# A change to a kernel

A Trainium2 kernel in raw Bass. Each change is traced through the code before it is run; then its result is given, and at the end why.

## The inputs

From the reference program:

~~~python
D_MODEL = 1024
BATCH = 1
SEQ = 256
DEPTH = 2
GRID_W = 64
CTX_LEN = 256
EPS = 1e-6
ROPE_THETA = 10000.0
Q_BLOCK = 128
FOURIER_WIDTH = D_MODEL // 4
FOURIER_GROUPS = 4
FOURIER_GROUP_DIM = FOURIER_WIDTH // FOURIER_GROUPS
DIFF_WIDTH = D_MODEL - FOURIER_WIDTH
DIFF_HEAD_DIM = 64
DIFF_V_DIM = 2 * DIFF_HEAD_DIM
DIFF_HEADS = DIFF_WIDTH // DIFF_V_DIM
IN_WIDTH_EVEN = 3 * DIFF_WIDTH + FOURIER_WIDTH
ATTN_SCALE = DIFF_HEAD_DIM ** -0.5
LAMBDA_STD = 0.1
CONV_WIDTH = 31
D_FF = -(-8 * D_MODEL // (3 * 256)) * 256
N_A_LAYERS = DEPTH // 2
N_B_LAYERS = DEPTH - N_A_LAYERS
D_RNN = D_MODEL
RG_HEADS = 4
RG_BLOCK = D_RNN // RG_HEADS
CONV_W = 4
RG_C = 8.0
HEAD_DIM = 128
N_HEADS = D_MODEL // HEAD_DIM
D_ATT = N_HEADS * HEAD_DIM
MOBA_BLOCK = 256
MOBA_TOPK = 3
Q_CHUNK = 16
NEG_INF = -1e30
_drawn_inputs = setup_inputs
def setup_inputs(seed=0):
    out = dict(first_inputs(seed))
    for name, value in second_inputs(seed + 1).items():
        if name != "x":
            out[name + "_2"] = value
    return out
def setup_inputs(seed=0):
    import zlib
    import numpy as np
    out = dict(_drawn_inputs(seed))
    spreads = {}
    factors = {'ev_lambda_q2': 8.0,
     'od_pw1_b': 8.0,
     'od_dw_b': 6.042,
     'od_ln_g': 3.55,
     'od_ln_b': 7.726,
     'od_pw2_b': 5.187,
     'norm_g_2': 5.685,
     'rg_conv_b_2': 7.574,
     'rg_b_a_2': 8.0,
     'rg_b_x_2': 8.0,
     'kv_norm_g_2': 8.0,
     'kv_mod_b_2': 8.0,
     'final_norm_g_2': 2.795}
    for name, (base, spread) in spreads.items():
        noise = np.random.default_rng([zlib.crc32(name.encode()), seed]).standard_normal(out[name].shape)
        drawn = base * np.exp(spread * noise) if base else spread * noise
        out[name] = jnp.asarray(drawn.astype(out[name].dtype))
    for name, factor in factors.items():
        out[name] = (out[name] * factor).astype(out[name].dtype)
    return out
~~~

## The kernel

This version passes the check below. Parts that the changes do not touch are left out, as marked.

~~~python
from contextlib import ExitStack
import concourse.bass as bass
from concourse import mybir
F32 = mybir.dt.float32
R32 = mybir.dt.float32r
BF16 = mybir.dt.bfloat16
ALU = mybir.AluOpType
ACT = mybir.ActivationFunctionType
AX_X = mybir.AxisListType.X
P = 128
D = 1024
KT = D // P
S = 256
NT = S // P
EPS = 1e-6
# ... lines 16 to 27 left out
N_SPLIT = 3
N_ALAND = 2
ADA0 = 8
def landing(u):
    return u + ADA0 // 2 if u < 2 else u + ADA0
# ... lines 33 to 38 stand in the diff
GATES = {0: "out", 3: "ffn0", 6: "pw2", 9: "ffn1", 12: "rg_out", 17: "att_out"}
ROW_ONLY = (0, 3, 9, 17)
SPREADS = ["out", "ffn0", "pw2", "pw2b", "ffn1", "rg_out", "att_out"]
BIASES_IN = {0: 1, 3: 4, 6: 4, 9: 5, 12: 7, 17: 7}
LOADS = ["out", "ffn0", "pw2b", "pw2", "ffn1", "rg_out", "att_out"]
# ... lines 44 to 51 left out
STAGES = [("in", 10), ("out", 4), ("ffn0", 3 * FCH), ("pw1", 8), ("pw2", 4), ("ffn1", 3 * FCH),
          ("rg_in", 8), ("rg_out", 4), ("kv", 8), ("att_in", 8), ("att_out", 4)]
# ... lines 54 to 74 left out
PLACE = _places()
# ... lines 76 to 86 left out
for _g, _rows in enumerate(ROW_GROUPS):
    _r = 0
    for _name, _count in _rows:
        COL[_name] = _g * P + _r
# ... lines 91 to 97 stand in the diff
LN_DVE_HI = (2, 5, 8, 11, 14)
STEPS = [("n_x", {**FIRST_HALF, "tr": KT, "full": 4, "hi": 4, "lo": 4}),
         ("n_ctx", {**FIRST_HALF, "tr": KT, "act_full": 4, "hi": 4, "lo": 4}),
         ("n_x2", {"tr": KT, "full": 4, "hi": 4, "lo": 4}), ("n_ctx2", {"tr": KT, "act_full": 4, "hi": 4, "lo": 4}),
         ("sub", {"ss": 12, "ms": 2, "rstd": 2, "xn": 2 * NT, "tr": 2 * HEADS, "full": HEADS, "hi": HEADS, "lo": HEADS}),
# ... lines 103 to 109 stand in the diff
STEPS_BEFORE = {}
_seen = {}
for _stage, _adds in STEPS:
    for _kind, _count in _adds.items():
        STEPS_BEFORE[_kind, _stage] = _seen.get(_kind, 0)
        _seen[_kind] = _seen.get(_kind, 0) + _count
ADDS = dict(STEPS)
# ... lines 117 to 126 left out
def at(base, i=None, step=0):
    return base if i is None else i * step + base
def build(nc, t_in, out):
    with ExitStack() as ctx:
        sems = {}
        def sem(name):
            if name not in sems:
                sems[name] = ctx.enter_context(nc.semaphore(name))
            return sems[name]
        def seen(kind, stage, n):
            return sem(kind), STEPS_BEFORE[kind, stage] + n
# ... lines 138 to 153 left out
        xn = place("xn", [P, NT, D], S1)
# ... lines 155 to 181 left out
        ss = small("ss", [P, 12])
        ms = small("ms", [P, 12])
        rstd = small("rstd", [P, 12])
        neg_half = small("neg_half", [P, 12])
        lam_tmp = small("lam_tmp", [P, 8])
        last_std = small("last_std", [P, NT])
# ... lines 188 to 257 left out
        bias_gate = place("bias_gate", [P, D], BIG + 34 * KB)
# ... lines 259 to 281 left out
        sq_half = place("sq_half", [P, 2, 512], BIG + 13 * KB)
# ... lines 283 to 309 left out
        def _(sp):
# ... lines 311 to 391 left out
            load_dense("rg_out", t_in["rg_w_out_2"][0], D)
# ... lines 393 to 395 left out
            pieces = [(0, slice(0, D)), (1, slice(0, D // 2)), (1, slice(D // 2, D))]
            for n, (t, cols) in enumerate(pieces):
                sp.wait_ge(sem("result"), n + 1)
                sp.dma_start(out[0, t * P:(t + 1) * P, cols], xn[:, t, cols]).then_inc(sem("stored"), 16)
            sp.wait_ge(sem("stored"), 16 * len(pieces))
        @block.gpsimd
        def _(pool):
# ... lines 403 to 406 left out
            pool.memset(eps_col[:, :], EPS).then_inc(sem("filled"), 1)
            pool.wait_ge(sem("filled"), 3)
            def pow_half(stage, n):
                pool.wait_ge(*seen("ms", stage, 1))
                pool.tensor_tensor(rstd[:, 0:n], ms[:, 0:n], neg_half[:, 0:n], ALU.pow).then_inc(sem("rstd"), 1)
            def pow_heads(part, a, b):
                pool.wait_ge(*seen("ms", "sub", part))
# ... lines 414 to 420 stand in the diff
                    a = 4 * q + j
                    if a >= N_ALAND:
                        pool.wait_ge(s_step, at(2 * (a - N_ALAND) + 2, i, 8))
                    pool.dma_start(a_land[j % 2][:, :].rearrange("p (k n) -> p k n", k=2),
# ... lines 425 to 483 left out
            pool.wait_ge(*seen("lo", "sub", HEADS))
# ... lines 485 to 508 left out
            pool.wait_ge(*seen("ss", "n_pw1", 2 * NT))
            pool.dma_start(waves[:, :, :], t_in["k_waves"].rearrange("(t p) n -> p t n", p=P)).then_inc(sem("conv_in"), 16)
            pool.dma_start(back[:, :, :], t_in["k_back"].rearrange("c p n -> p c n")).then_inc(sem("conv_in"), 16)
            pool.wait_ge(*seen("lo", "n_pw1", NT * KT))
            load_gate("pw2b", bias_rows)
            pool.wait_ge(sem("gate_in"), gate_landed("pw2b"))
            for n in range(2 * NT):
                t, cols = n // 2, slice(512 * (n % 2), 512 * (n % 2) + 512)
# ... lines 517 to 526 left out
            load_row("final_g", bias_gate, "final_g_in")
            load_job(11, mod[0], D, range(2))
            pool.wait_ge(sem("xres"), 12)
            load_gate("ffn1", gate)
            pool.wait_ge(s_used, BASE["ffn1"] + 1)
            load_bias(12, mod_b[0:1, 2 * D:3 * D])
            load_bias(17, mod_b[1:2, 2 * D:3 * D])
# ... lines 534 to 545 stand in the diff
            pool.memset(ru_pad[:, :, 0:RG_CONV - 1], 0.0).then_inc(sem("ru_zero"), 1)
            for n, name in enumerate(("rg_w_a_2", "rg_w_x_2")):
                pool.wait_ge(s_step, 8 * 16 - 2 + 2 * n)
                pool.dma_start(rg_w[n][:, :, :, :], t_in[name][0].rearrange("h (k p) j -> p h k j", p=P)).then_inc(sem(f"rg_w{n}"), 16)
# ... lines 550 to 553 left out
            load_gate("rg_out", gate)
            pool.wait_ge(sem("rg_gates"), len(RG_GROUPS))
            load_job(16, mod[1], D, range(2))
            pow_tiles("n_kv")
# ... lines 558 to 565 left out
        def _(act):
# ... lines 567 to 574 left out
            def job_copy(q, i=None, kept=None):
# ... lines 576 to 583 left out
                if i is not None:
                    act.activation(kept_rows[:, bass.ds(i * 256, 256)], COLS[:, 256:512], ACT.Copy).then_inc(sem("rows_kept"), 1)
                if kept is not None:
                    act.activation(kept_rows[:, kept * 256:kept * 256 + 256], COLS[:, 256:512], ACT.Copy).then_inc(sem("rows_kept"), 1)
                act.activation(rows_of(q)[:, :], src[:, 256:512], ACT.Copy).then_inc(s_rows, 1)
            def norm_square(stage, src, junk):
                for t in range(NT):
                    act.activation(junk[:, t, :], src[:, t, :], ACT.Square,
                                   accum_out=ss[:, t:t + 1]).then_inc(sem("ss"), 1)
            def half_squares(stage, residual_steps, ns=range(2 * NT), tiles_first=False):
                for n in ns:
                    t, c = (n // 2, n % 2) if tiles_first else (n % 2, n // 2)
                    act.wait_ge(sem("xres"), residual_steps + n + 1)
                    if n >= 2:
# ... lines 598 to 604 stand in the diff
                    act.wait_ge(*seen("full", stage, first + n + 1))
                    act.activation(hi[:, k, :], full[:, k, :], ACT.Copy).then_inc(sem("hi"), 1)
            def split_half(u, h):
                n = landing(u)
# ... lines 609 to 611 left out
                cols = slice(UNIT // 2 * h, UNIT // 2 * h + UNIT // 2)
# ... lines 613 to 617 left out
            def tile_hi(stage, full, hi, shift, banks, unit, residual_steps=None):
                def upper(t, k):
                    cols = slice(t * P, t * P + P)
                    act.wait_ge(*seen("tr", stage, KT * t + 8))
                    act.activation(full[:, k, cols], bank[banks[t][1]][:, P * (k - 4):P * (k - 4) + P], ACT.Identity,
                                   scale=a_col[:, k:k + 1], bias=mc(shift, k, 1)).then_inc(sem("act_full"), 1)
                for t in range(NT):
                    cols = slice(t * P, t * P + P)
# ... lines 626 to 630 left out
                    for k in range(KT):
                        if (t, k) == (0, 6) and residual_steps is not None:
                            half_squares(stage, residual_steps, (3,))
                        act.wait_ge(*(seen("full", stage, 4 * t + k + 1) if k < 4 else seen("act_full", stage, 4 * t + k - 3)))
                        act.activation(hi[:, k, cols], full[:, k, cols], ACT.Copy).then_inc(sem("hi"), 1)
# ... lines 636 to 668 left out
            norm_square("n_x", x, xn)
# ... lines 670 to 673 left out
            def x_hi(stage, ks):
                for n, k in enumerate(ks):
                    act.wait_ge(*seen("full", stage, n + 1))
                    act.activation(xT_hi[:, k, :], xfull[:, k, :], ACT.Copy).then_inc(sem("hi"), 1)
            def ctx_operand(stage, ks):
                for n, k in enumerate(ks):
                    act.wait_ge(*seen("tr", stage, 4 * (n // 2) + 4))
                    act.activation(ctx_full[:, k, :], bank[4 + n // 2][:, 256 * (k % 2):256 * (k % 2) + 256], ACT.Identity,
                                   scale=b_col[:, k:k + 1], bias=mcol_ctx[:, k:k + 1]).then_inc(sem("act_full"), 1)
                for n, k in enumerate(ks):
                    act.wait_ge(*seen("act_full", stage, n + 1))
                    act.activation(ctxT_hi[:, k, :], ctx_full[:, k, :], ACT.Copy).then_inc(sem("hi"), 1)
# ... lines 686 to 689 left out
            act.wait_ge(*seen("rstd", "n_x", 1))
# ... lines 691 to 728 left out
            act.activation(sp_c[:, 1, :], sp_c[:, 0, :], ACT.Exp, scale=-1.0).then_inc(sem("sp_exp"), 1)
# ... lines 730 to 749 left out
            def exps(n):
                for c in range(2):
# ... lines 752 to 754 left out
                    act.activation(prob[:, n % 2, c, :], bank[2 * (n % 2) + c][:, :], ACT.Exp, scale=0.125,
                                   bias=nb[:, n % 2, c:c + 1], accum_out=esum[:, n % 2, c:c + 1]).then_inc(sem("d_exp"), 1)
            def head_out(n):
# ... lines 758 to 760 left out
                act.activation(o, bank[o_bank(n)][:, 0:P], ACT.Copy, scale=rsum[:, n % 4, 0:1]).then_inc(sem("d_o"), 1)
                if n >= 2:
                    act.wait_ge(*seen("ss", "sub", n - 1))
                act.wait_ge(sem("d_o"), n + 1)
                act.activation(sq_junk[:, n % 2, :], o, ACT.Square,
                               accum_out=ss[:, n:n + 1]).then_inc(sem("ss"), 1)
# ... lines 767 to 769 left out
            def late_value(src, t, ready):
                act.wait_ge(*ready)
# ... lines 772 to 800 left out
            head_out(len(ITS) - 1)
            job_copy(2)
            full_hi("sub", o_full, xT_hi, range(4, HEADS), 4)
            act.wait_ge(sem("four_y"), 1)
            for f in range(2):
# ... lines 806 to 812 stand in the diff
                    split_hi(BASE[stage] + 2)
                split_hi(BASE[stage] + 3)
                split_hi(BASE[stage] + 4)
                if stage == "out":
                    half_squares(after, residual_steps, (0, 1, 2))
# ... lines 818 to 831 left out
            def ffn(layer, loops, first_job):
# ... lines 833 to 836 left out
                def silu_tile(t, ready):
                    act.wait_ge(*ready)
# ... lines 839 to 884 left out
                after = ("n_pw1", "n_rg")[layer]
# ... lines 886 to 906 left out
            act.activation(rln[:, 0:1], eps_col[:, 0:1], ACT.Sqrt)
            act.wait_ge(sem("ln_mean_mm"), 1)
            act.activation(mean[:, :], bank[4][:, 0:S], ACT.Copy, scale=1.0 / D).then_inc(sem("ln_mean"), 1)
            for k in range(KT):
                act.wait_ge(sem("ln_xc"), k + 1)
                act.activation(csq[:, k, :], conv[:, k, :], ACT.Square).then_inc(sem("ln_sq"), 1)
            act.wait_ge(sem("ln_var_mm"), 1)
            act.wait_ge(sem("filled"), 5)
            act.activation(rln[:, :], bank[5][:, 0:S], ACT.Sqrt, scale=1.0 / D, bias=eps_col[:, 0:1]).then_inc(sem("ln_std"), 1)
            for n in range(NT * KT):
                k, cols = n % KT, slice(n // KT * P, n // KT * P + P)
                act.wait_ge(sem("ln_norm"), n + 1)
                act.activation(xfull[:, k, cols], csq[:, k, cols], ACT.Silu, scale=pc("od_ln_g", k),
                               bias=pc("od_ln_b", k)).then_inc(sem("full"), 1)
                if n not in LN_DVE_HI:
                    act.wait_ge(*seen("full", "ln", n + 1))
                    act.activation(xT_hi[:, k, cols], xfull[:, k, cols], ACT.Copy).then_inc(sem("hi"), 1)
            dense_out("pw2", "n_ffn1", 8)
            ffn(1, 5, 10)
            tile_hi("n_rg", xfull, xT_hi, V_MOD0, AFTER_FFN, BASE["rg_in"] + 2, 12)
# ... lines 927 to 939 left out
            def rg_sigmoids(g):
# ... lines 941 to 950 left out
                if n == 0:
                    act.wait_ge(sem("rg_conv"), RG_CONV * 4 * (h // 2 + 1))
                    for k in (2 * h, 2 * h + 1):
                        act.wait_ge(sem("rg_sig"), rg_sigs(0, k))
                        act.activation(b_seq[:, k, :], r_gate[:, k, :], ACT.Tanh, scale=sp_c[:, 7, k:k + 1]).then_inc(sem("rg_th"), 1)
# ... lines 956 to 971 left out
            for k in range(KT):
                act.wait_ge(sem("rg_th"), k + 1)
                act.activation(r_gate[:, k, :], r_gate[:, k, :], ACT.Exp, scale=sp_c[:, 7, k:k + 1]).then_inc(sem("rg_a"), 1)
# ... lines 975 to 981 left out
            for k in range(KT):
                act.wait_ge(sem("rg_m"), k + 1)
                act.activation(b_seq[:, k, :], b_seq[:, k, :], ACT.Sqrt, scale=-0.25).then_inc(sem("rg_sqrt"), 1)
# ... lines 985 to 990 left out
            for k in range(4, KT):
                act.wait_ge(*seen("full", "rg", k + 1))
                act.activation(xT_hi[:, k, :], y_full[:, k, :], ACT.Copy).then_inc(sem("hi"), 1)
            dense_out("rg_out", "n_kv", 16)
            tile_hi("n_kv", kv_full, xT_hi, V_KV, AFTER_DENSE, BASE["kv"] + 2, 16)
# ... lines 996 to 1044 left out
            def gate_tanh(c, t):
# ... lines 1046 to 1049 left out
                act.activation(a_tok[:, t, :], ag[:, t, 512 * (c - 2):512 * (c - 2) + 512], ACT.Tanh,
                               scale=0.5).then_inc(sem("ag_tanh"), 1)
            def out_hi(m):
                act.wait_ge(*seen("tr", "ao", 4 * m + 4 if m < 2 else 11 + m))
                src, hi, _ = turned_out(m)
                act.activation(hi, src, ACT.Copy).then_inc(sem("hi"), 1)
# ... lines 1056 to 1083 left out
            act.activation(last_std[:, 0:1], eps_col[:, 0:1], ACT.Sqrt)
# ... lines 1085 to 1089 left out
        def _(dve):
            count = [0]
            def link(ins):
                count[0] += 1
                ins.then_inc(sem("dve_chain"), 1)
                dve.wait_ge(sem("dve_chain"), count[0])
# ... lines 1096 to 1118 left out
            def job_cols(q, i=None):
                v = JOBS[q]
                dve.wait_ge(s_red, at(cols_upto(q), i, 1))
                if i is None:
# ... lines 1123 to 1129 left out
            def norm_stats(stage, src, dst, n=NT, width=D):
                dve.wait_ge(*seen("ss", stage, n))
                dve.tensor_scalar(ms[:, 0:n], ss[:, 0:n], 1.0 / width, EPS, ALU.mult, ALU.add).then_inc(sem("ms"), 1)
                dve.wait_ge(*seen("rstd", stage, 1))
                if dst is not None:
                    for t in range(NT):
                        dve.tensor_scalar(dst[:, t, :], src[:, t, :], rstd[:, t:t + 1], None, ALU.mult).then_inc(sem("xn"), 1)
            def mod_cols(g, v_scale):
                link(dve.scalar_tensor_tensor(out=a_col[:, :], in0=mc(v_scale), scalar=1.0, in1=g, op0=ALU.add, op1=ALU.mult))
            def full_lo(stage, full, hi, lo, banks, a, b, ks=range(KT), turns=2 * KT, whole=False, first=0):
                if whole:
                    dve.wait_ge(*seen("tr", stage, turns))
                def low(n):
                    dve.wait_ge(*seen("hi", stage, first + n + 1))
                    dve.tensor_tensor(lo[:, ks[n], :], full[:, ks[n], :], hi[:, ks[n], :].bitcast(F32),
                                      ALU.subtract).then_inc(sem("lo"), 1)
                for n, k in enumerate(ks):
                    if not whole and k % 2 == 0:
                        dve.wait_ge(*seen("tr", stage, 2 * k + 4))
                    src = banks[k // 2][:, 256 * (k % 2):256 * (k % 2) + 256]
                    if b is None:
                        ins = dve.tensor_scalar(full[:, k, :], src, a(k), None, ALU.mult)
                    else:
                        ins = dve.tensor_scalar(full[:, k, :], src, a(k), b(k), ALU.mult, ALU.add)
                    ins.then_inc(sem("full"), 1)
# ... lines 1155 to 1158 left out
            def residual(c, t, b, wait):
                cols = slice(512 * c, 512 * c + 512)
# ... lines 1161 to 1163 left out
                link(dve.tensor_tensor(part, bank[b][:, :], gate[:, cols], ALU.mult))
                dve.tensor_tensor(x[:, t, cols], x[:, t, cols], part, ALU.add).then_inc(sem("xres"), 1)
            def residual_late(c, t, b, wait, between):
                cols = slice(512 * c, 512 * c + 512)
# ... lines 1168 to 1172 left out
                dve.tensor_tensor(part, bank[b][:, :], gate[:, cols], ALU.mult).then_inc(sem("dve_chain"), 1)
                between()
                dve.wait_ge(sem("dve_chain"), done)
                dve.tensor_tensor(x[:, t, cols], x[:, t, cols], part, ALU.add).then_inc(sem("xres"), 1)
            def weighted_square(t, c):
# ... lines 1178 to 1208 stand in the diff
                dve.wait_ge(*ready)
                return dve.tensor_tensor(w_lo[PLACE[u]][:, cols], w_land[n % N_LAND][:, cols],
                                         w_hi[PLACE[u]][:, cols].bitcast(F32), ALU.subtract)
            def half_ready(u):
                return sem("w_hi_half"), HALVED.index(u) + 1
            def tile_operand(stage, full, hi, lo, shift, banks, between, unit, squares=2 * NT):
                def low(n):
                    t, k = n // KT, n % KT
                    cols = slice(t * P, t * P + P)
                    dve.wait_ge(*seen("hi", stage, n + 1))
                    dve.tensor_tensor(lo[:, k, cols], full[:, k, cols], hi[:, k, cols].bitcast(F32),
                                      ALU.subtract).then_inc(sem("lo"), 1)
                for n in range(NT * KT):
                    t, k = n // KT, n % KT
                    if n == 4:
                        for step in between:
                            residual(*step)
                        if stage == "n_rg":
# ... lines 1227 to 1233 left out
                    if k < 4:
                        if k == 0:
                            dve.wait_ge(*seen("tr", stage, n + 4))
                        dve.tensor_scalar(full[:, k, t * P:t * P + P], bank[banks[t][0]][:, P * k:P * k + P],
                                          a_col[:, k:k + 1], mc(shift, k, 1), ALU.mult, ALU.add).then_inc(sem("full"), 1)
# ... lines 1239 to 1259 left out
            def scale_half(h):
                ks = slice(4 * h, 4 * h + 4)
                dve.wait_ge(sem("ada0_cols"), 2 * h + 2)
                dve.wait_ge(sem("cols_in"), 2)
                for col, scales in ((a_col, mcol), (b_col, mcol_ctx)):
                    link(dve.scalar_tensor_tensor(out=col[:, ks], in0=scales[:, KT + 4 * h:KT + 4 * h + 4], scalar=1.0,
# ... lines 1266 to 1268 left out
            def x_full(k):
                stage, n = x_stage(k)
                dve.wait_ge(*seen("tr", stage, 4 * (n // 2) + 4))
                dve.tensor_scalar(xfull[:, k, :], bank[4 + n // 2][:, 256 * (k % 2):256 * (k % 2) + 256], a_col[:, k:k + 1],
                                  mc(0, k, 1), ALU.mult, ALU.add).then_inc(sem("full"), 1)
            def x_low(k):
                stage, n = x_stage(k)
                dve.wait_ge(*seen("hi", stage, n + 1))
                dve.tensor_tensor(xT_lo[:, k, :], xfull[:, k, :], xT_hi[:, k, :].bitcast(F32), ALU.subtract).then_inc(sem("lo"), 1)
            def ctx_lows(stage, ks):
                for n, k in enumerate(ks):
                    dve.wait_ge(*seen("hi", stage, n + 1))
                    dve.tensor_tensor(ctxT_lo[:, k, :], ctx_full[:, k, :], ctxT_hi[:, k, :].bitcast(F32),
                                      ALU.subtract).then_inc(sem("lo"), 1)
            norm_stats("n_x", x, xn)
# ... lines 1284 to 1311 left out
            def lambda_dots():
# ... lines 1313 to 1318 left out
                link(dve.tensor_scalar(sp_c[:, 2, :], lam, -1.0, 0.0, ALU.mult, ALU.max))
                dve.scalar_tensor_tensor(out=sp_c[:, 0, :], in0=sp_c[:, 2, :], scalar=2.0, in1=lam,
                                         op0=ALU.mult, op1=ALU.add).then_inc(sem("sp_abs"), 1)
            def lambda_difference():
                dve.wait_ge(sem("lam_exp"), 1)
                link(dve.tensor_tensor(lam_tmp[:, 4:5], lam_tmp[:, 3:4], lam_tmp[:, 2:3], ALU.subtract))
                link(dve.tensor_scalar(lam_tmp[:, 5:6], lam_tmp[:, 4:5], -(1.0 - SUB_SCALE), None, ALU.add))
            def series_begun():
                dve.wait_ge(sem("sp_exp"), 1)
                link(dve.tensor_scalar(sp_c[:, 3, :], sp_c[:, 1, :], 2.0, None, ALU.add))
                link(dve.reciprocal(sp_c[:, 4, :], sp_c[:, 3, :]))
                link(dve.tensor_tensor(sp_c[:, 3, :], sp_c[:, 1, :], sp_c[:, 4, :], ALU.mult))
                link(dve.tensor_tensor(sp_c[:, 4, :], sp_c[:, 3, :], sp_c[:, 3, :], ALU.mult))
                link(dve.tensor_scalar(sp_c[:, 5, :], sp_c[:, 4, :], 1.0 / 17, 1.0 / 15, ALU.mult, ALU.add))
            def series_terms(ns):
                for n in ns:
                    link(dve.tensor_tensor(sp_c[:, 5, :], sp_c[:, 5, :], sp_c[:, 4, :], ALU.mult))
# ... lines 1336 to 1405 left out
            def heads_mean(h0, h1):
                a, b = 2 * h0, 2 * h1
                dve.wait_ge(*seen("ss", "sub", b))
                dve.tensor_scalar(ms[:, a:b], ss[:, a:b], 1.0 / P, EPS, ALU.mult, ALU.add).then_inc(sem("ms"), 1)
            def heads_normed(part, h0, h1):
                dve.wait_ge(*seen("rstd", "sub", part))
                r = rstd[:, 2 * h0:2 * h1].rearrange("p (h t) -> p t h", t=NT)
                for t in range(NT):
                    o = o_tok[:, t, h0 * P:h1 * P].rearrange("p (h e) -> p h e", e=P)
                    dve.tensor_tensor(o, o, r[:, t, :].unsqueeze(2).broadcast_to([P, h1 - h0, P]), ALU.mult).then_inc(sem("xn"), 1)
            for n, (h, t) in enumerate(ITS):
# ... lines 1417 to 1438 left out
                if n == 10:
                    heads_normed(1, 0, 4)
                    link(dve.tensor_scalar(a_col[:, 0:1], pc("ev_subln_g"), SUB_SCALE, None, ALU.mult))
# ... lines 1442 to 1446 left out
            full_lo("sub", o_full, xT_hi, xT_lo, bank[2:5], lambda k: a_col[:, 0:1], None, range(4, HEADS), first=4)
# ... lines 1448 to 1493 left out
            def ffn(layer, loops, first_job, left):
# ... lines 1495 to 1542 left out
                name, after = f"ffn{layer}", ("n_pw1", "n_rg")[layer]
# ... lines 1544 to 1552 left out
                else:
                    dve.wait_ge(sem("gate_out"), gate_stored("rg_out"))
# ... lines 1555 to 1559 left out
                if layer == 1:
                    mod_cols(pc("norm_g_2", 0, KT), V_MOD0 + 1)
                    link(dve.tensor_tensor(a_col[:, :], a_col[:, :], pc("final_g", 0, KT), ALU.mult))
                split_lo(end + 4 + layer)
                dve.wait_ge(sem("gate_in"), gate_landed(name))
                residual(*steps[0])
                residual(*steps[1])
                gated_lo(1, hT_lo[:, :, 0:P], hT_hi[:, :, 0:P])
# ... lines 1568 to 1574 stand in the diff
                    tile_normed(after, 0)
                    residual(*steps[2])
                else:
                    residual_late(*steps[2], lambda: tile_normed(after, 0))
# ... lines 1579 to 1598 left out
            def times_taps(c):
# ... lines 1600 to 1608 left out
                cols = slice(256 * c, 256 * c + 256)
# ... lines 1610 to 1615 left out
                if c >= 1:
                    dve.wait_ge(sem("conv_z"), 2 * c + 2)
                    before = z_sum[:, 0:2] if c == 1 else z_sum[:, 8:10]
                    link(dve.tensor_tensor(z_sum[:, 8:10], before, z_sum[:, 2 * c:2 * c + 2], ALU.add))
# ... lines 1620 to 1637 left out
            for n in (4, 2, 1):
                link(dve.tensor_tensor(sums[:, 0:n], sums[:, 0:n], sums[:, n:2 * n], ALU.add))
            link(dve.tensor_scalar(sums[:, 0:1], sums[:, 0:1], 1.0 / D, None, ALU.mult))
            link(dve.tensor_scalar(dw_bias[:, 0:KT], pc("od_dw_b", 0, KT), sums[:, 0:1], None, ALU.subtract))
# ... lines 1642 to 1669 left out
            def ln_low(n):
                k, cols = n % KT, slice(n // KT * P, n // KT * P + P)
                if n in LN_DVE_HI:
                    dve.wait_ge(*seen("full", "ln", n + 1))
                    link(dve.tensor_copy(xT_hi[:, k, cols], xfull[:, k, cols]))
                else:
                    dve.wait_ge(*seen("hi", "ln", n + 1 - sum(m < n for m in LN_DVE_HI)))
                dve.tensor_tensor(xT_lo[:, k, cols], xfull[:, k, cols], xT_hi[:, k, cols].bitcast(F32),
                                  ALU.subtract).then_inc(sem("lo"), 1)
            for n in range(NT * KT):
                k, cols = n % KT, slice(n // KT * P, n // KT * P + P)
                if k == 0:
                    link(dve.reciprocal(rln[:, cols], rln[:, cols]))
# ... lines 1683 to 1692 left out
            tile_operand("n_rg", xfull, xT_hi, xT_lo, V_MOD0, AFTER_FFN, left, BASE["rg_in"] + 2)
# ... lines 1694 to 1729 left out
            dve.wait_ge(*seen("rstd", "n_final", 1))
# ... lines 1731 to 1743 left out
            def rg_low(k):
                dve.wait_ge(*seen("hi", "rg", k + 1))
                dve.tensor_tensor(xT_lo[:, k, :], y_full[:, k, :], xT_hi[:, k, :].bitcast(F32),
                                  ALU.subtract).then_inc(sem("lo"), 1)
# ... lines 1748 to 1755 left out
            def rg_outputs(ks):
                for k in ks:
                    dve.wait_ge(sem("rg_h"), k + 1)
                    dve.wait_ge(sem("rg_turned"), 5 + k // 2)
                    dve.tensor_tensor(y_full[:, k, :], uc[:, k, :], gT[:, k, :], ALU.mult).then_inc(sem("full"), 1)
# ... lines 1761 to 1769 left out
            left = dense_residual("rg_out", "n_kv")
            tile_operand("n_kv", kv_full, xT_hi, xT_lo, V_KV, AFTER_DENSE, left, BASE["kv"] + 2)
            for stage in ("kv", "att_in"):
                if stage == "att_in":
# ... lines 1774 to 1777 left out
                    full_lo("n_att", kv_full, xT_hi, xT_lo, [bank[b] for b in N_ATT_BANKS], lambda k: a_col[:, k:k + 1],
# ... lines 1779 to 1788 left out
            def a_max(n):
# ... lines 1790 to 1793 left out
                link(dve.reduce_max(mx[:, b, 0:1], bank[2 + b][:, 0:keys], AX_X))
# ... lines 1795 to 1801 left out
            def gate_doubled(c, t):
                cols = slice(512 * c, 512 * c + 512)
# ... lines 1804 to 1806 left out
            def rows_gated(c, t):
                cols = slice(512 * c, 512 * c + 512)
# ... lines 1809 to 1812 left out
            def out_lo(m):
                dve.wait_ge(*seen("hi", "ao", m + 1))
                src, hi, lo = turned_out(m)
                dve.tensor_tensor(lo, src, hi.bitcast(F32), ALU.subtract).then_inc(sem("lo"), 1)
            a_max(0)
            for n in range(len(A_ITS)):
# ... lines 1819 to 1823 left out
                link(dve.reciprocal(rsum[:, n % 4, 0:1], esum[:, n % 2, 0:1]))
                if n >= 1:
                    a_out(n - 1)
                if n in (1, 2, 3, 4, 7, 8, 10, 14):
                    first = n in (1, 3, 7, 10)
                    u = BASE["att_in"] + {1: 6, 2: 6, 3: 7, 4: 7, 7: 8, 8: 8, 10: 9, 14: 9}[n]
                    if first:
# ... lines 1831 to 1848 left out
            def last_rows(t, cols):
                dve.scalar_tensor_tensor(out=xn[:, t, cols], in0=x[:, t, cols], scalar=rstd[:, t:t + 1], in1=last_gate[:, cols],
                                         op0=ALU.mult, op1=ALU.mult).then_inc(sem("result"), 1)
            left = dense_residual("att_out", "n_last")
            last_rows(0, slice(0, D))
# ... lines 1854 to 1856 left out
            last_rows(1, slice(0, D // 2))
            last_rows(1, slice(D // 2, D))
        @block.tensor
        def _(pe):
            def three(dst, hi, lo, whi, wlo, start, stop):
                pe.matmul(dst, hi, whi, start=start, stop=False)
                pe.matmul(dst, hi, wlo, start=False, stop=False)
                return pe.matmul(dst, lo, whi, start=False, stop=stop)
            def unit_wait(u, i=None):
                pe.wait_ge(s_lo, at(u + 1, i, 6))
            def half(u, j, hi, lo, banks, last=None, ready=None, ts=range(NT), ks=range(4), part=False):
                wh = w_hi[PLACE[u]][:, :].rearrange("p (k n) -> p k n", k=4)
                wl = w_lo[PLACE[u]][:, :].rearrange("p (k n) -> p k n", k=4)
# ... lines 1870 to 1876 stand in the diff
                        kt = 4 * j + k
                        ins = three(banks[t][:, :], hi[:, kt, t * P:t * P + P], lo[:, kt, t * P:t * P + P],
                                    wh[:, k, :], wl[:, k, :], kt == 0, kt == KT - 1)
                    if part and j == 1 and t == 0:
                        ins.then_inc(sem("part"), 1)
                if last is not None:
                    ins.then_inc(last, 1)
                return ins
            def turn_blocks(stage, src, k0):
                pe.wait_ge(*seen("xn", {"n_x2": "n_x", "n_ctx2": "n_ctx"}.get(stage, stage), NT))
                for k in (k0, k0 + 1):
                    for t in range(NT):
# ... lines 1889 to 1896 stand in the diff
                if not turned:
                    turn_tile(stage, 0, banks)
                if stage == "n_pw1":
                    spectra(1)
# ... lines 1901 to 1903 left out
                turn_tile(stage, 1, banks)
# ... lines 1905 to 1907 left out
            def gate_mid(stage):
                def mid():
                    if stage == "rg_out":
# ... lines 1911 to 1971 left out
            for k in (0, 2):
                turn_blocks("n_x", xn, k)
# ... lines 1974 to 1987 left out
            for k in range(2):
                pe.wait_ge(*seen("lo", "n_x", k + 1))
# ... lines 1990 to 1997 left out
            pe.wait_ge(*seen("full", "n_x", 4))
# ... lines 1999 to 2003 left out
            pe.wait_ge(*seen("act_full", "n_ctx", 4))
# ... lines 2005 to 2009 left out
            turn_blocks("n_x2", xn, 4)
            half(1, 0, ctxT_hi, ctxT_lo, bank[6:8], s_used, None, (1,), (2, 3))
            pe.wait_ge(sem("ada0_cols"), 4)
            turn_blocks("n_x2", xn, 6)
# ... lines 2014 to 2019 left out
            pe.wait_ge(*seen("act_full", "n_ctx2", 4))
# ... lines 2021 to 2065 left out
            def turn_heads_out(heads):
                if heads[0] == 0:
                    pe.wait_ge(sem("d_exp"), 2 * len(ITS))
                pe.wait_ge(*seen("xn", "sub", NT if heads[0] == 0 else 2 * NT))
                for h in heads:
                    for t in range(NT):
                        pe.transpose(bank[2 + h // 2][:, 256 * (h % 2) + t * P:256 * (h % 2) + t * P + P],
                                     o_tok[:, t, h * P:h * P + P], ident[:, :]).then_inc(sem("tr"), 1)
# ... lines 2074 to 2105 left out
            def late_value_products(src, j, ts=range(NT)):
                u = 8 + j
                unit_wait(u)
                hi, lo = (xT_hi, xT_lo) if src == 0 else (ctxT_hi, ctxT_lo)
# ... lines 2110 to 2169 left out
            def dense(stage, n_chunks, ready=None, after=None, before=None, parts=True, job=(), turn_banks=None,
                      norm_after=None, mid=None, within=None, first=None, lower=None):
                for c in range(n_chunks):
# ... lines 2173 to 2175 left out
                    banks = bank[2 * (c % 2):2 * (c % 2) + 2]
# ... lines 2177 to 2186 left out
                    elif c == 1 and parts and n_chunks == 2:
                        for t in range(NT):
                            for j in range(2):
# ... lines 2190 to 2192 left out
                                if (t, j) != (1, 1) or norm_after is None:
                                    hi, lo = lower if j == 0 and lower is not None else (xT_hi, xT_lo)
# ... lines 2195 to 2222 left out
            def ffn(layer, loops, first_job):
# ... lines 2224 to 2230 left out
                def down_products(u, order, hi, lo, stop=False, first=False):
                    wh = w_hi[PLACE[u]][:, :].rearrange("p (k n) -> p k n", k=2)
                    wl = w_lo[PLACE[u]][:, :].rearrange("p (k n) -> p k n", k=2)
# ... lines 2234 to 2243 left out
                def down(c, u, i=None, first=False):
# ... lines 2245 to 2247 left out
                    down_products(u, order, turned_hi, turned_lo, False, first).then_inc(s_used, 1)
# ... lines 2249 to 2444 left out
            for c in range(4):
# ... lines 2446 to 2459 left out
                if c == 3:
                    unit_wait(BASE["rg_out"])
# ... lines 2462 to 2498 left out
            for k in range(KT):
                if k == 4:
                    pe.wait_ge(sem("kv_rows"), 4)
                for t in range(NT):
                    pe.transpose(bank[N_ATT_BANKS[k // 2]][:, 256 * (k % 2) + t * P:256 * (k % 2) + t * P + P],
                                 xn[:, t, k * P:k * P + P], ident[:, :]).then_inc(sem("tr"), 1)
# ... lines 2505 to 2525 left out
            def a_v(n):
# ... lines 2527 to 2530 left out
                if n in (11, 12):
                    pe.wait_ge(*seen("lo", "ao", n - 10))
# ... lines 2533 to 2552 left out
            def turn_out(k, t):
                dst = turned_out(k // 2 if k < 4 else k - 2)[0]
                pe.transpose(dst[:, (256 * (k % 2) if k < 4 else 0) + t * P:][:, 0:P], ao[:, t, k * P:k * P + P], ident[:, :]).then_inc(sem("tr"), 1)
# ... lines 2556 to 2571 left out
            def att_out_chunk(u, banks):
# ... lines 2573 to 2592 left out
                for k in range(4):
                    pe.wait_ge(*seen("lo", "ao", 3 + k))
# ... lines 2595 to 2650 left out
~~~

## The check

Each version is built for the chip and then run in the instruction-level simulator with its race detector on. The run must end, and the outputs must be finite and agree with the reference within bounds. A version can fail by a data race, a semaphore race, a deadlock, NaN or inf, wrong values, a read of memory that it has not written, or a refusal by the build. The simulator fills memory that was never written with NaN and refuses most reads of bytes that still belong to an earlier tile.

## Change 1, to the kernel above

~~~diff
--- before.py
+++ after.py
@@ -33,6 +33,7 @@
 IN_UNITS = [(0, 0), (2, 0), (0, 1), (2, 1), (1, 0), (1, 1), (3, 0), (3, 1), (4, 0), (4, 1)]
 TAKEN = [0, 2, 1, 3]
 FCH = D_FF // 256
+ROOT_D = D ** -0.5
 NEG = -1e30
 V_MOD0, V_KV, V_MOD1 = 12, 15, 17
 JOBS = list(range(2, 20))
@@ -91,7 +92,7 @@
         _r += _count
 FIRST_HALF = {"ss": NT, "ms": 1, "rstd": 1, "xn": NT}
 SPLIT = {"full": KT, "hi": KT, "lo": KT}
-TILED = {"ss": 2 * NT, "ms": NT, "rstd": NT, "xn": NT, "tr": NT * KT, "full": NT * 4, "act_full": NT * 4, "hi": NT * KT,
+TILED = {"ss": 2 * NT, "ms": NT, "rstd": NT, "xn": 2 * NT, "tr": NT * KT, "full": NT * 4, "act_full": NT * 4, "hi": NT * KT,
          "lo": NT * KT}
 RESCALED = {"ss": 2 * NT, "ms": NT, "rstd": NT, "xn": NT}
 PRODUCT = {"part": 2}
@@ -103,7 +104,7 @@
          ("out", PRODUCT), ("n_ffn0", TILED), ("ffn0", {"part": 3}), ("n_pw1", TILED),
          ("ln", {"full": 2 * KT, "hi": 2 * KT - len(LN_DVE_HI), "lo": 2 * KT}), ("pw2", PRODUCT),
          ("n_ffn1", TILED), ("ffn1", {"part": 3}),
-         ("n_rg", TILED), ("n_final", {"rstd": 1}), ("rg", SPLIT), ("rg_out", PRODUCT), ("n_kv", TILED), ("n_att", {"tr": 2 * KT, **SPLIT}),
+         ("n_rg", {**TILED, "ms": 2 * NT}), ("n_final", {"rstd": 1}), ("rg", SPLIT), ("rg_out", PRODUCT), ("n_kv", TILED), ("n_att", {"tr": 2 * KT, **SPLIT}),
          ("ao", {"tr": 2 * KT, "hi": 6, "lo": 6}), ("att_out", PRODUCT), ("n_last", RESCALED)]
 HALVED = [0, BASE["out"] + 5, BASE["ffn0"] + 2, BASE["pw1"] + 1, BASE["pw1"] + 2, BASE["pw2"] + 5, BASE["ffn1"] + 2, BASE["rg_in"] + 2,
           BASE["rg_out"] + 5, BASE["kv"] + 2, BASE["att_in"] + 6, BASE["att_in"] + 7, BASE["att_in"] + 8, BASE["att_in"] + 9]
@@ -414,7 +415,7 @@
                 pool.tensor_tensor(rstd[:, a:b], ms[:, a:b], neg_half[:, a:b], ALU.pow).then_inc(sem("rstd"), 1)
             def pow_tiles(stage, ts=range(NT)):
                 for t in ts:
-                    pool.wait_ge(*seen("ms", stage, t + 1))
+                    pool.wait_ge(*seen("ms", stage, 2 * t + 1 if stage == "n_rg" else t + 1))
                     pool.tensor_tensor(rstd[:, t:t + 1], ms[:, t:t + 1], neg_half[:, t:t + 1], ALU.pow).then_inc(sem("rstd"), 1)
             def load_job(q, w, col, units=range(4), i=None):
                 for j in units:
@@ -534,12 +535,15 @@
             load_job(11, mod[0], D, range(2, 4))
             pool.wait_ge(sem("final_g_in"), 16)
             pool.tensor_tensor(bias_gate[:, :], bias_gate[:, :], bias_gate[:, :], ALU.mult).then_inc(sem("final_sq"), 1)
+            pool.wait_ge(sem("final_sq"), 1)
+            pool.tensor_scalar(bias_gate[:, :], bias_gate[:, :], EPS, None, ALU.add).then_inc(sem("final_sq"), 1)
             load_job(12, mod[0], 2 * D)
             load_job(13, t_in["kv_mod_w_2"], 0)
             gate_rows(12)
             load_job(14, t_in["kv_mod_w_2"], D)
             load_job(15, mod[1], 0)
             pow_tiles("n_rg")
+            pool.wait_ge(*seen("ms", "n_rg", 2 * NT))
             pool.tensor_tensor(rstd[:, 4:4 + NT], ms[:, 4:4 + NT], neg_half[:, 0:NT], ALU.pow).then_inc(sem("rstd"), 1)
             pool.wait_ge(sem("xres"), 16)
             load_row("final_g", gate, "final_row_in")
@@ -598,7 +602,7 @@
                         act.wait_ge(*seen("ss", stage, n - 1))
                     if n >= 2 and stage == "n_rg":
                         act.wait_ge(sem("ss_final"), n - 1)
-                    act.activation(sq_half[:, n % 2, :], x[:, t, 512 * c:512 * c + 512], ACT.Square,
+                    act.activation(sq_half[:, n % 2, :], x[:, t, 512 * c:512 * c + 512], ACT.Square, scale=ROOT_D,
                                    accum_out=ss[:, 2 * t + c:2 * t + c + 1]).then_inc(sem("ss"), 1)
             def full_hi(stage, full, hi, ks=range(KT), first=0):
                 for n, k in enumerate(ks):
@@ -806,7 +810,7 @@
                 act.activation(xT_hi[:, HEADS + f, :], bank[6][:, 256 * f:256 * f + 256], ACT.Copy).then_inc(sem("four_hi"), 1)
             def last_deviation(t):
                 act.wait_ge(*seen("ms", "n_last", t + 1))
-                act.activation(last_std[:, t:t + 1], ms[:, t:t + 1], ACT.Sqrt, scale=1.0 / D,
+                act.activation(last_std[:, t:t + 1], ms[:, t:t + 1], ACT.Sqrt,
                                bias=eps_col[:, 0:1]).then_inc(sem("rstd"), 1)
             def dense_out(stage, after, residual_steps):
                 if stage not in ("pw2", "att_out"):
@@ -1178,31 +1182,32 @@
                 n = 2 * t + c
                 dve.wait_ge(*seen("ss", "n_rg", n + 1))
                 dve.tensor_tensor_reduce(sq_half[:, n % 2, :], sq_half[:, n % 2, :], bias_gate[:, 512 * c:512 * c + 512],
-                                         1.0 / D, 0.0, ALU.mult, ALU.add, ss[:, 4 + n:5 + n]).then_inc(sem("ss_final"), 1)
+                                         1.0, 0.0, ALU.mult, ALU.add, ss[:, 4 + n:5 + n]).then_inc(sem("ss_final"), 1)
             def tile_mean(stage, t, squares):
                 mean_sq = ms[:, t:t + 1]
                 if stage == "n_rg":
                     weighted_square(t, 1)
                 else:
                     dve.wait_ge(*seen("ss", stage, squares))
+                first, second = ss[:, 2 * t:2 * t + 1], ss[:, 2 * t + 1:2 * t + 2]
                 if stage == "n_rg":
                     dve.wait_ge(sem("ss_final"), 2 * t + 2)
-                    halves = ss[:, 0:8].rearrange("p (w n) -> p w n", w=2)
-                    link(dve.tensor_tensor(ss[:, 8 + 2 * t:10 + 2 * t], halves[:, :, 2 * t], halves[:, :, 2 * t + 1], ALU.add))
-                    link(dve.tensor_scalar(ms[:, 4 + t:5 + t], ss[:, 8 + 2 * t:9 + 2 * t], 1.0 / D, EPS, ALU.mult, ALU.add))
-                    dve.scalar_tensor_tensor(out=mean_sq, in0=ms[:, 4 + t:5 + t], scalar=EPS, in1=ss[:, 9 + 2 * t:10 + 2 * t],
-                                             op0=ALU.mult, op1=ALU.add).then_inc(sem("ms"), 1)
+                    dve.scalar_tensor_tensor(out=mean_sq, in0=ss[:, 4 + 2 * t:5 + 2 * t], scalar=EPS * EPS,
+                                             in1=ss[:, 5 + 2 * t:6 + 2 * t], op0=ALU.add, op1=ALU.add).then_inc(sem("ms"), 1)
+                    dve.scalar_tensor_tensor(out=ms[:, 4 + t:5 + t], in0=first, scalar=EPS, in1=second,
+                                             op0=ALU.add, op1=ALU.add).then_inc(sem("ms"), 1)
                 elif stage == "n_last":
-                    dve.tensor_tensor(mean_sq, ss[:, 2 * t:2 * t + 1], ss[:, 2 * t + 1:2 * t + 2], ALU.add).then_inc(sem("ms"), 1)
+                    dve.tensor_tensor(mean_sq, first, second, ALU.add).then_inc(sem("ms"), 1)
                 else:
-                    link(dve.tensor_tensor(mean_sq, ss[:, 2 * t:2 * t + 1], ss[:, 2 * t + 1:2 * t + 2], ALU.add))
-                    dve.tensor_scalar(mean_sq, mean_sq, 1.0 / D, EPS, ALU.mult, ALU.add).then_inc(sem("ms"), 1)
+                    dve.scalar_tensor_tensor(out=mean_sq, in0=first, scalar=EPS, in1=second,
+                                             op0=ALU.add, op1=ALU.add).then_inc(sem("ms"), 1)
             def last_reciprocal(t):
                 dve.wait_ge(*seen("rstd", "n_last", t + 1))
                 link(dve.reciprocal(rstd[:, t:t + 1], last_std[:, t:t + 1]))
             def tile_normed(stage, t):
                 dve.wait_ge(*seen("rstd", stage, t + 1))
-                dve.tensor_scalar(xn[:, t, :], x[:, t, :], rstd[:, t:t + 1], None, ALU.mult).then_inc(sem("xn"), 1)
+                for cols in (slice(0, D // 2), slice(D // 2, D)):
+                    dve.tensor_scalar(xn[:, t, cols], x[:, t, cols], rstd[:, t:t + 1], None, ALU.mult).then_inc(sem("xn"), 1)
             def split_lo_half(u, h, ready):
                 n = landing(u)
                 cols = slice(UNIT // 2 * h, UNIT // 2 * h + UNIT // 2)
@@ -1568,7 +1573,7 @@
                 if layer == 0:
                     job_cols(last_job)
                 else:
-                    dve.wait_ge(sem("final_sq"), 1)
+                    dve.wait_ge(sem("final_sq"), 2)
                     weighted_square(0, 0)
                 tile_mean(after, 0, 2)
                 if layer == 0:
@@ -1870,7 +1875,13 @@
                 for t in ts:
                     for k in ks:
                         if ready is not None and ADDS[ready]["lo"] == NT * KT:
-                            pe.wait_ge(*seen("lo", ready, KT * t + 4 * j + k + 1))
+                            n, kt = KT * t + 4 * j + k + 1, 4 * j + k
+                            pe.wait_ge(*seen("hi", ready, n))
+                            pe.matmul(banks[t][:, :], hi[:, kt, t * P:t * P + P], wh[:, k, :], start=kt == 0, stop=False)
+                            pe.matmul(banks[t][:, :], hi[:, kt, t * P:t * P + P], wl[:, k, :], start=False, stop=False)
+                            pe.wait_ge(*seen("lo", ready, n))
+                            ins = pe.matmul(banks[t][:, :], lo[:, kt, t * P:t * P + P], wh[:, k, :], start=False, stop=kt == KT - 1)
+                            continue
                         elif ready is not None and t == 0:
                             n = k + 1 if ready in ("n_x2", "n_ctx2") else 4 * j + k + 1
                             pe.wait_ge(*seen("lo", ready, min(n, ADDS[ready]["lo"])))
@@ -1889,8 +1900,9 @@
                         pe.transpose(bank[4 + k0 // 2 % 2][:, 256 * (k % 2) + t * P:256 * (k % 2) + t * P + P],
                                      src[:, t, k * P:k * P + P], ident[:, :]).then_inc(sem("tr"), 1)
             def turn_tile(stage, t, banks):
-                pe.wait_ge(*seen("xn", stage, t + 1))
                 for k in range(KT):
+                    if k % 4 == 0:
+                        pe.wait_ge(*seen("xn", stage, 2 * t + k // 4 + 1))
                     pe.transpose(bank[banks[t][k // 4]][:, P * (k % 4):P * (k % 4) + P],
                                  xn[:, t, k * P:k * P + P], ident[:, :]).then_inc(sem("tr"), 1)
             def first_chunk(stage, u, banks, turned=False):
~~~

### Trace

1. The diff in order.
 - `ROOT_D` is a new Python constant, 1/32.
 - `TILED["xn"]` goes from NT=2 to 2*NT=4.
 - `n_rg` gets `"ms": 2 * NT`.
 - `pow_tiles` waits `2 * t + 1` on `ms` for `n_rg`.
 - Pool adds EPS to `bias_gate` in place, raising `final_sq` to 2, and waits for all four `n_rg` `ms` steps before `rstd[:, 4:6]`.
 - `half_squares` squares with `scale=ROOT_D`; `last_deviation` loses `scale=1.0 / D`.
 - `weighted_square` loses its 1/D; `tile_mean` is rewritten over `ss` and `ms`.
 - `tile_normed` writes `xn` in two column halves.
 - DVE waits `final_sq` at 2.
 - PE `half` waits `hi`, runs two matmuls, waits `lo`, runs the third, whenever `ADDS[ready]["lo"] == NT * KT`.
 - `turn_tile` waits `xn` once per four blocks.

2. Scaling. Square(x/32) is x²/1024, so each `ss` half is already a share of the mean. The ordinary branch forms `first + EPS + second`, which equals the old `(first+second)/D + EPS`. For `n_last` the sum goes to `Sqrt` with bias `eps_col`, again the same. `norm_square` keeps unscaled squares and `norm_stats` keeps `1.0 / width`, so that pair agrees.

3. The `n_rg` algebra. The old value was EPS*(mean(x²)+EPS) + mean(x²g²). Now `bias_gate` holds g²+EPS, so the two weighted halves sum to mean(x²g²)+EPS*mean(x²), and the scalar `EPS * EPS` supplies the rest. Columns: `weighted_square(t, c)` writes `ss[:, 4 + n]` with n=2t+c; for t=1 those are 6 and 7, exactly `4 + 2 * t` and `5 + 2 * t`. The formula is equal.

4. Is the doubled `bias_gate` ordered? Pool squares it, increments `final_sq` to 1, waits 1, adds EPS, increments to 2. DVE waits 2 before `weighted_square(0, 0)`, and the other three come later on DVE. The Pool self-wait also covers the GpSimd warning that consecutive Pool instructions are no barrier. Both operands are SBUF, so the add does not touch PSUM.

5. Counts on `ms`. For t=0 DVE raises 1 (`ms[0]`) and 2 (`ms[4]`); for t=1, 3 and 4. Pool waits 1, then 3, then 4 before reading `ms[:, 4:6]`. Could DVE stall before raising 4? In `tile_mean` both writes precede the `tile_normed` wait on `rstd`, and Pool needs only 1 to give the first `rstd`. No cycle arises. DVE reads `ss` after `seen("ss", "n_rg", 2t+2)` in `weighted_square` and after `ss_final` at 2t+2.

6. Counts on `xn`. `tile_normed` raises 2t+1 after columns 0 to 511 and 2t+2 after 512 to 1023. `turn_tile` waits 2t+1 at k=0 and 2t+2 at k=4; block 3 ends at column 512 and block 7 at 1024. For t=1 the waits are 3 and 4, the last equal to 2*NT. The first half is still issued by DVE after `rstd`, so whatever bank release the old wait carried is carried by the first increment too. These counts hold.

7. The PE change for tiled stages. `tile_hi` raises `hi` once per (t, k) in order, 16 in all, so `n = KT * t + 4 * j + k + 1` names the block read. For t=0, j=0, k=0, n=1; for t=1, j=1, k=3, n=16. The third matmul waits for `lo` n. The start and stop flags match `three`. Tiled stages are sound.

8. Which other stages satisfy `ADDS[ready]["lo"] == NT * KT`, that is 16? `SPLIT` has 8 and `sub` has HEADS. But `("ln", {"full": 2 * KT, "hi": 2 * KT - len(LN_DVE_HI), "lo": 2 * KT})` has `lo` 16 and `hi` 16-5=11. Does the new branch cope with it? ACT raises `hi` only `if n not in LN_DVE_HI`; blocks 2, 5, 8, 11 and 14 are copied by DVE with `link(dve.tensor_copy(xT_hi...))`, which raises `dve_chain` only. The DVE code itself subtracts these: `n + 1 - sum(m < n for m in LN_DVE_HI)`. The new PE wait makes no such subtraction.

9. Run with ready `"ln"`, t=0, j=0. At k=2, n=3, PE waits three `hi` steps; ACT gives those from blocks 0, 1 and 3. PE then reads `xT_hi[:, 2, 0:128]`, which DVE writes. The old wait, `lo` at 3, followed that copy; the new one names an ACT step, so the RAW order on block 2 rests only on how far the DVE loop lags, in lines 1683 to 1692, left out. That is a possible race.

10. Next t=1, j=0: n runs 9, 10, 11, 12. Waits up to 11 are met when ACT has finished block 15. The wait for 12 exceeds the 11 that `ln` provides. The next `hi` increment belongs to `n_ffn1`, from `tile_hi` after `dense_out("pw2", "n_ffn1", 8)`. That ACT code waits on `xres` past 8 and on the normed tiles, which need the pw2 residual, hence the pw2 products that PE has not issued. PE waits on ACT, ACT on DVE, DVE on PE. With j=1 the same holds: n is 13 to 16.

11. Is `half` entered with `"ln"`? The `dense` call for pw2 is among left-out lines. pw2 consumes `xT_hi` and `xT_lo` made by the `ln` stage, `dense` takes a `ready` argument, and the former `lo` formula `KT * t + 4 * j + k + 1` is precisely the order in which `ln_low` raises `lo`. That makes it the natural path, though not a printed one.

12. Weighing. Scaling, `ms`, `xn` and `final_sq` all close. The fault is the `hi` count of `ln`: 11 steps against a wait for 12, a stall on every schedule once `"ln"` is passed. The block 2 read is earlier but depends on the unseen lag, so it ranks second. The forecast is a deadlock at pw2.

Verdict before the run: it deadlocks (chance of passing: 15 in 100).

### Result

The version failed with a data race.

~~~text
RaceCondition: Single-core race (core 0)
READ(xT_hi_70) without proper synchronization with prior op WRITE(xT_hi_70) which is DVE instruction #522, but this READ is only synchronized with DVE instructions through #520.
Prior Instruction I-3494 : DVE TensorCopy wait:S[full]>=33 out=[dt.float32r@xT_hi_70_set+512:[[2048, 128], [1, 128]]] in=[dt.float32@xfull_74_set+512:[[2048, 128], [1, 128]]]  update:S[dve_chain]++1
Current Instruction I-6613 :  PE Matmult wait:S[hi]>=57 out=[dt.float32@bank0_set:[[512, 128], [1, 512]]] in=[dt.float32r@w_hi1_56_set+1024:[[2048, 128], [1, 512]], dt.float32r@xT_hi_70_set+512:[[2048, 128], [1, 128]]] start_tensor_calc=False stop_tensor_calc=False tile_size=(128, 128) tile_position=(0, 0) 
~~~

## Trying a fix

Step 9: `xT_hi` at offset 512 is block 2, copied by DVE #522 (I-3494); PE read I-6613 waits `hi` 57 and is synchronized with DVE only through #520. The repair must count `hi` without `LN_DVE_HI` blocks and wait `lo` for those, which also cures step 10's unreachable count.

~~~diff
--- before.py
+++ after.py
@@ -1877,5 +1877,7 @@
                         if ready is not None and ADDS[ready]["lo"] == NT * KT:
                             n, kt = KT * t + 4 * j + k + 1, 4 * j + k
-                            pe.wait_ge(*seen("hi", ready, n))
+                            skipped = LN_DVE_HI if ready == "ln" else ()
+                            kind, count = ("lo", n) if n - 1 in skipped else ("hi", n - sum(m < n for m in skipped))
+                            pe.wait_ge(*seen(kind, ready, count))
                             pe.matmul(banks[t][:, :], hi[:, kt, t * P:t * P + P], wh[:, k, :], start=kt == 0, stop=False)
                             pe.matmul(banks[t][:, :], hi[:, kt, t * P:t * P + P], wl[:, k, :], start=False, stop=False)
~~~

Blocks 2, 5, 8, 11 and 14 now wait for the `lo` step that follows their DVE copy. The other eleven use `hi` counts 1 to 11, block 15 giving 16 - 5 = 11, so neither the race nor the stall remains. Later tiled stages have not been seen to run: a matmul released by `hi` could reach a bank that a DVE residual still reads, and left-out `xn` waits may hold old counts. Chance of passing: 80 in 100.

The patched version passed the check.

The pass confirms that the race is gone and that `"ln"` no longer asks for more `hi` steps than it has, though the patched version was not run on a chip. The patch cures the fault and keeps the early matmuls for eleven `"ln"` blocks. The five blocks copied by DVE give up that overlap, because their `lo` wait also covers the subtraction. The word "must" in the fix was too strict: keeping the `lo` wait for every `"ln"` block, as before the change, would also order these reads. The forecast's bank and `xn` risks concerned left-out lines and did not show.

## Why change 1 failed

The rule, stated in the Trainium skill's architecture overview, is that engines run in parallel and synchronize only through semaphores. Before the change, the `lo` wait protected this read: `ln_low` links the copy before the subtraction that raises `lo`. The copy itself signals only `dve_chain`, which the new PE wait does not cover. A chip could be harmed: PE could multiply stale `xT_hi`.

The trace in hindsight. Step 9 found the exact access and writer. Step 12 then went wrong: "it ranks second". The deadlock was placed first because the trace held it certain ("a stall on every schedule"), although PE reaches block 2 (t=0, n=3) before the wait for 12 (t=1, n=12), and the message names that read, not a stall.

Step 9 was right that the order rests on DVE's lag. The printed ACT loop has block 3 wait only on `ln_norm` and its own `full`, with no wait on the block 2 copy. Through this wait an order could come only if DVE raised `ln_norm` 4 after that copy. The exact lag is not printed, and the message shows that no such order exists.

The arithmetic of steps 8 to 10 holds: `hi` ends at 11 and the wait for 12 would likely hang. No run reached that stall. The patched version does not have it, since its `hi` waits for `"ln"` end at 11 and its other five blocks wait on `lo`, which has 16 steps.

To carry over. When a wait moves from a consumer's semaphore (`lo`) to a producer's (`hi`), check for each stage and block that the new count can be reached, and only after that block's write, whichever engine makes it. A block that the new semaphore does not count needs its order from another wait, unless the engine that raises the awaited count had itself waited for something raised after that block's write. Where a missing step gives both an early unordered read and a later starved wait, weigh the one that the reading engine issues first.
